# A change to a kernel

A Trainium2 kernel in Tile. Each change is traced through the code before it is run; then its result is given, and at the end why.

## The inputs

From the reference program:

~~~python
D_MODEL = 1024
BATCH = 1
SEQ = 2048
DEPTH = 2
N_A_LAYERS = DEPTH // 2
N_B_LAYERS = DEPTH - N_A_LAYERS
SSM_EXPAND = 2
D_INNER = SSM_EXPAND * D_MODEL
SSM_HEAD_DIM = 64
SSM_HEADS = D_INNER // SSM_HEAD_DIM
SSM_GROUPS = 4
SSM_STATE = 128
CONV_WIDTH = 4
CHUNK = 256
CONV_DIM = D_INNER + 2 * SSM_GROUPS * SSM_STATE
SSM_IN_DIM = D_INNER + CONV_DIM + SSM_HEADS
MLA_HEADS = 16
QK_NOPE = 64
QK_ROPE = 32
V_HEAD = 64
Q_LORA = 384
KV_LORA = 256
ROPE_BASE = 10000.0
Q_BLOCK = 128
MLA_IN_DIM = Q_LORA + MLA_HEADS * V_HEAD
EPS = 1e-6
kernel_name = "yoco_mamba2_mla_hybrid"
~~~

The reference program's inputs, by name, type and shape:

~~~text
x: float32 [1, 2048, 1024]
positions: int32 [1, 2048]
g_pre: float32 [2, 1024]
ssm_w_in: float32 [1, 1024, 5152]
ssm_conv_w: float32 [1, 4, 3072]
ssm_conv_b: float32 [1, 3072]
ssm_dt_bias: float32 [1, 32]
ssm_A_log: float32 [1, 32]
ssm_D: float32 [1, 32]
ssm_g_out: float32 [1, 2048]
ssm_w_out: float32 [1, 2048, 1024]
kv_g_in: float32 [1024]
kv_w_down: float32 [1024, 288]
kv_g_latent: float32 [256]
kv_w_up: float32 [256, 2048]
mla_w_in: float32 [1, 1024, 1408]
mla_g_q: float32 [1, 384]
mla_w_uq: float32 [1, 384, 1536]
mla_w_out: float32 [1, 1024, 1024]
g_final: float32 [1024]
~~~

## The kernel

This version passes the check below.

~~~python
from contextlib import ExitStack
import numpy as np
import concourse.bass as bass
import concourse.tile as tile
from concourse import mybir
from concourse._compat import with_exitstack
F32 = mybir.dt.float32
F32R = mybir.dt.float32r
BF16 = mybir.dt.bfloat16
I32 = mybir.dt.int32
AF = mybir.ActivationFunctionType
ALU = mybir.AluOpType
AX = mybir.AxisListType
PSUM = bass.MemoryType.PSUM
DRAM = bass.MemoryType.DRAM
P = 128
T = 2048
D = 1024
DI = 2048
G = 4
H = 32
NH = 16
EPS = 1e-6
TB = 512
NB = T // TB
KD = D // P
NEG = -1.0e30
WRAW = 3
WSP = 7
NHT = 7
NP = 44
LAG = 20
DEPTH = 2
CREDIT = {1: ("TV",), 2: ("", "TVTV"), 3: ("", "TV", "TVTV"), 4: ("", "TV", "", "TVTVTV")}
MAGIC = 12582912.0
TWO_PI = 6.283185307179586
PI_LO = 3.1415925
INV = [
    1.0, 0.5623413324356079, 0.3162277638912201, 0.17782793939113617,
    0.10000000149011612, 0.05623413249850273, 0.03162277489900589, 0.017782794311642647,
    0.009999999776482582, 0.005623413249850273, 0.003162277629598975, 0.0017782794311642647,
    0.0010000000474974513, 0.000562341301701963, 0.0003162277571391314, 0.00017782794020604342,
]
C1, C2, C3 = 6.28125, 1.93500518798828125e-3, 3.01991598196e-7
class Net:
    def __init__(self, tc, a):
        self.tc, self.nc, self.a = tc, tc.nc, a
        self.n = 0
        self.lag = 4
    def name(self, s):
        self.n += 1
        return f"{s}_{self.n}"
    def t(self, pool, tag, shape, dt=F32, bufs=None):
        return pool.tile(shape, dt, name=self.name(tag), tag=tag, bufs=bufs)
    def mm3(self, out, l_hi, l_lo, r_hi, r_lo, start, stop):
        mm = self.nc.tensor.matmul
        mm(out, l_hi, r_hi, start=start, stop=False)
        mm(out, l_hi, r_lo, start=False, stop=False)
        mm(out, l_lo, r_hi, start=False, stop=stop)
    def split(self, hi, lo, src, scale=None):
        nc = self.nc
        if scale is None:
            nc.scalar.activation(hi, src, AF.Copy)
            nc.vector.tensor_tensor(lo, src, hi.bitcast(F32), ALU.subtract)
        else:
            nc.scalar.activation(hi, src, AF.Copy, scale=scale)
            nc.vector.scalar_tensor_tensor(lo, src, scale, hi.bitcast(F32), ALU.mult, ALU.subtract)
    def wunit(self, src, n, scale=None):
        raw = self.t(self.wp, "wraw", [P, TB], bufs=WRAW)
        self.nc.sync.dma_start(raw[:, :n], src)
        w = self.t(self.wp, "wsp", [P, 2, TB], F32R, bufs=WSP)
        self.split(w[:, 0, :n], w[:, 1, :n], raw[:, :n], scale)
        return w
    def rsqrt(self, pool, ms, n):
        v = self.nc.vector
        x = self.t(pool, "rsx", [P, 4])[:, :n]
        v.tensor_scalar(x, ms, EPS, None, ALU.add)
        b = self.t(pool, "rsb", [P, 4], I32)[:, :n]
        v.tensor_scalar(b, x.bitcast(I32), 1, None, ALU.logical_shift_right)
        y = self.t(pool, "rsy", [P, 4], bufs=6)[:, :n]
        v.tensor_scalar(y.bitcast(I32), b, -1, 0x5F3759DF, ALU.mult, ALU.add)
        for _ in range(3):
            s = self.t(pool, "rss", [P, 4])[:, :n]
            v.tensor_tensor(s, y, y, ALU.mult)
            q = self.t(pool, "rsq", [P, 4])[:, :n]
            v.scalar_tensor_tensor(q, x, -0.5, s, ALU.mult, ALU.mult)
            y2 = self.t(pool, "rsy", [P, 4], bufs=6)[:, :n]
            v.scalar_tensor_tensor(y2, q, 1.5, y, ALU.add, ALU.mult)
            y = y2
        return y
    def rows_rms(self, tiles, junk, width):
        nc = self.nc
        ms = self.t(self.sm, "ms", [P, 4])
        for i, (x, j) in enumerate(zip(tiles, junk)):
            nc.scalar.activation(j, x, AF.Square, scale=float(width) ** -0.5,
                                 accum_out=ms[:, i:i + 1])
        return self.rsqrt(self.sm, ms[:, :len(tiles)], len(tiles))
    def transposed(self, tiles, k, tag="tr"):
        ps = self.t(self.pp, tag, [P, TB])
        for i, x in enumerate(tiles):
            self.nc.tensor.transpose(ps[:, i * P:(i + 1) * P], x[:, k * P:(k + 1) * P], self.ident)
        return ps
    def constants(self, cp):
        nc, a = self.nc, self.a
        self.ident = cp.tile([P, P], F32, name="ident")
        self.triu = cp.tile([P, P], F32, name="triu")
        nc.sync.dma_start(self.ident, a["c_ident"])
        nc.sync.dma_start(self.triu, a["c_triu"])
    def mamba(self, ctx):
        tc, nc, a = self.tc, self.nc, self.a
        cp = ctx.enter_context(tc.tile_pool(name="fc", bufs=1))
        self.wp = ctx.enter_context(tc.tile_pool(name="wp", bufs=4))
        self.sp = ctx.enter_context(tc.tile_pool(name="sp", bufs=2))
        self.sm = ctx.enter_context(tc.tile_pool(name="sm", bufs=4))
        self.pp = ctx.enter_context(tc.tile_pool(name="pp", bufs=2, space=PSUM))
        self.fd = ctx.enter_context(tc.tile_pool(name="fd", bufs=2, space=DRAM))
        def const(name, shape, src):
            t = cp.tile(shape, F32, name=name)
            nc.sync.dma_start(t, src)
            return t
        self.ones = cp.tile([P, P], F32, name="ones")
        nc.vector.memset(self.ones, 1.0)
        self.g0 = const("g0", [P, KD], a["g_pre0"])
        self.go = const("go", [P, 16], a["ssm_g_out"])
        cw = const("cw", [P, 24 * 4], a["conv_w"])
        cb = const("cb", [P, 24], a["conv_b"])
        self.cw = cp.tile([P, 24 * 4], F32, name="cwh")
        self.cb = cp.tile([P, 24], F32, name="cbh")
        nc.vector.tensor_scalar(self.cw, cw, 0.5, None, ALU.mult)
        nc.vector.tensor_scalar(self.cb, cb, 0.5, None, ALU.mult)
        self.dtb = const("dtb", [P, H], a["ssm_dt_bias"].partition_broadcast(P))
        self.ea = const("ea", [P, H], a["ssm_A_log"].partition_broadcast(P))
        nc.scalar.activation(self.ea, self.ea, AF.Exp)
        self.Dsk = const("Dsk", [P, H], a["ssm_D"].partition_broadcast(P))
        self.halo = cp.tile([P, 24, 3], F32, name="halo")
        nc.vector.memset(self.halo, 0.0)
        wdt = self.t(self.wp, "wraw", [P, TB], bufs=WRAW)
        nc.sync.dma_start(wdt[:, :KD * H].rearrange("p (k c) -> p k c", k=KD),
                          a["ssm_w_in"][:, DI + 3072:].rearrange("(k p) c -> p k c", p=P))
        self.wdt = cp.tile([P, 2, KD * H], F32R, name="wdt")
        self.split(self.wdt[:, 0, :], self.wdt[:, 1, :], wdt[:, :KD * H])
        self.state = [None] * G
        self.xT, self.dtv, self.conv, self.sz, self.yT, self.rr, self.hs = {}, {}, {}, {}, {}, {}, {}
        items = [(b, g) for b in range(NB) for g in range(G)]
        for part in (self.prep(0), self.steps(0), self.xbc(0, 0), self.zgate(0, 0)):
            for _ in part:
                pass
        for n, (b, g) in enumerate(items):
            parts, total = [], 0
            if n:
                parts.append(self.outp(*items[n - 1]))
                total += 8
            if n + 1 < len(items):
                if g == G - 1:
                    parts += [self.prep(b + 1), self.steps(b + 1)]
                    total += 5
                parts += [self.xbc(*items[n + 1]), self.zgate(*items[n + 1])]
                total += 24
            scan, done, step = self.ssd(b, g), 0, 0
            for part in parts:
                for _ in part:
                    step += 1
                    while done * total < 12 * step and done < 12:
                        next(scan, None)
                        done += 1
            for _ in scan:
                pass
        for _ in self.outp(*items[-1]):
            pass
    def prep(self, b):
        nc = self.nc
        xT = [self.t(self.sp, "xT", [P, 2, TB], F32R, bufs=9) for _ in range(KD)]
        for half in range(2):
            t0 = b * TB + half * 256
            xs = [self.t(self.sp, "h", [P, D], bufs=NHT) for _ in range(2)]
            for i in range(2):
                nc.sync.dma_start(xs[i], self.a["x"][t0 + i * P:t0 + (i + 1) * P, :])
            r = self.rows_rms(xs, [self.t(self.sp, "big", [P, D], bufs=2) for _ in xs], D)
            for i in range(2):
                nc.vector.tensor_scalar(xs[i], xs[i], r[:, i:i + 1], None, ALU.mult)
            cols = slice(half * 256, half * 256 + 256)
            for k in range(KD):
                ps = self.transposed(xs, k)
                self.split(xT[k][:, 0, cols], xT[k][:, 1, cols], ps[:, :256], self.g0[:, k:k + 1])
                if k % 4 == 3:
                    yield
        self.xT[b] = xT
    def xbc(self, b, g):
        nc, w_in, xT = self.nc, self.a["ssm_w_in"], self.xT[b]
        outs = []
        for chans, tag, bufs in (([16 + g, 20 + g], "BC", 4), ([4 * g + j for j in range(4)], "xs", 8)):
            banks = [self.t(self.pp, "mm", [P, TB], bufs=4) for _ in chans]
            for k in range(KD):
                rows = slice(k * P, (k + 1) * P)
                if tag == "BC":
                    raw = self.t(self.wp, "wraw", [P, TB], bufs=WRAW)
                    both = w_in[rows, DI + DI:DI + DI + 1024].rearrange("p (n q c) -> p n q c", n=2, q=G)
                    nc.sync.dma_start(raw[:, :256].rearrange("p (n c) -> p n c", n=2),
                                      both[:, :, g, :])
                    w = self.t(self.wp, "wsp", [P, 2, TB], F32R, bufs=WSP)
                    self.split(w[:, 0, :256], w[:, 1, :256], raw[:, :256])
                else:
                    w = self.wunit(w_in[rows, DI + g * 512:DI + (g + 1) * 512], 512)
                for i in range(len(chans)):
                    s = slice(i * P, (i + 1) * P)
                    self.mm3(banks[i], w[:, 0, s], w[:, 1, s], xT[k][:, 0, :], xT[k][:, 1, :],
                             k == 0, k == KD - 1)
                yield
            for i, ch in enumerate(chans):
                raw = self.t(self.sp, "craw", [P, TB + 3], bufs=2)
                nc.gpsimd.tensor_copy(raw[:, 0:3], self.halo[:, ch, :])
                nc.scalar.activation(raw[:, 3:], banks[i], AF.Copy)
                nc.gpsimd.tensor_copy(self.halo[:, ch, :], raw[:, TB:TB + 3])
                acc = self.t(self.sp, "cacc", [P, TB], bufs=2)
                wk = [self.cw[:, 4 * ch + k:4 * ch + k + 1] for k in range(4)]
                nc.scalar.activation(acc, raw[:, 0:TB], AF.Identity, scale=wk[0], bias=self.cb[:, ch:ch + 1])
                for k in range(1, 4):
                    nc.vector.scalar_tensor_tensor(acc, raw[:, k:k + TB], wk[k], acc, ALU.mult, ALU.add)
                o = self.t(self.sp, tag, [P, TB], bufs=bufs)
                nc.scalar.activation(o, acc, AF.Tanh)
                nc.vector.scalar_tensor_tensor(o, o, 1.0, acc, ALU.add, ALU.mult)
                outs.append(o)
        self.conv[b, g] = outs
    def zgate(self, b, g):
        nc, xT = self.nc, self.xT[b]
        banks = [self.t(self.pp, "mm", [P, TB], bufs=4) for _ in range(4)]
        for k in range(KD):
            w = self.wunit(self.a["ssm_w_in"][k * P:(k + 1) * P, g * 512:(g + 1) * 512], 512)
            for i in range(4):
                s = slice(i * P, (i + 1) * P)
                self.mm3(banks[i], xT[k][:, 0, s], xT[k][:, 1, s], w[:, 0, :], w[:, 1, :],
                         k == 0, k == KD - 1)
            yield
        out = []
        for i in range(4):
            sz = self.t(self.sp, "sz", [P, TB], bufs=5)
            nc.scalar.activation(sz, banks[i], AF.Tanh, scale=0.5)
            nc.vector.scalar_tensor_tensor(sz, sz, 1.0, banks[i], ALU.add, ALU.mult)
            out.append(sz)
        self.sz[b, g] = out
    def outp(self, b, g):
        nc, a, t0 = self.nc, self.a, b * TB
        if g == 0:
            self.hs[b] = [self.t(self.sp, "h", [P, D], bufs=NHT) for _ in range(4)]
            for i in range(4):
                nc.sync.dma_start(self.hs[b][i], a["x"][t0 + i * P:t0 + (i + 1) * P, :])
        hs, yT, rr = self.hs[b], self.yT.pop((b, g)), self.rr.pop((b, g))
        for n in range(2):
            banks = [self.t(self.pp, "mm", [P, TB], bufs=4) for _ in range(4)]
            for j in range(4):
                r0 = g * 512 + j * P
                w = self.wunit(a["ssm_w_out"][r0:r0 + P, n * 512:(n + 1) * 512], 512,
                               self.go[:, 4 * g + j:4 * g + j + 1])
                for i in range(4):
                    self.mm3(banks[i], yT[i][:, 0, j, :], yT[i][:, 1, j, :], w[:, 0, :], w[:, 1, :],
                             j == 0, j == 3)
                if j < 3:
                    yield
            for i in range(4):
                hv = hs[i][:, n * 512:(n + 1) * 512]
                nc.vector.scalar_tensor_tensor(hv, banks[i], rr[:, i:i + 1], hv, ALU.mult, ALU.add)
            yield
        if g == G - 1:
            for i in range(4):
                nc.sync.dma_start(self.h_d[t0 + i * P:t0 + (i + 1) * P, :], hs[i])
                if "dbg_h" in a:
                    nc.sync.dma_start(a["dbg_h"][t0 + i * P:t0 + (i + 1) * P, :], hs[i])
    def steps(self, b):
        nc, v, xT = self.nc, self.nc.vector, self.xT[b]
        ps = self.t(self.pp, "tr", [P, TB])
        for k in range(KD):
            h = slice(k * H, (k + 1) * H)
            self.mm3(ps[0:H, :], self.wdt[:, 0, h], self.wdt[:, 1, h], xT[k][:, 0, :], xT[k][:, 1, :],
                     k == 0, k == KD - 1)
        wk = [self.t(self.sp, "big", [P, D], bufs=2) for _ in range(2)]
        rt = wk[1][0:H, 512:1024]
        nc.scalar.activation(rt, ps[0:H, :], AF.Copy)
        ps = self.t(self.pp, "tr", [P, TB])
        for c in range(4):
            nc.tensor.transpose(ps[:, c * H:(c + 1) * H], rt[:, c * P:(c + 1) * P], self.ident[0:H, 0:H])
        raw, e, q, p, dA, cT = (wk[0][:, n * P:n * P + P] for n in range(6))
        def tmp(tag):
            return self.t(self.sp, tag, [P, P])
        def b4(x):
            return x.unsqueeze(1).to_broadcast([P, 4, H])
        def v4(x):
            return x.rearrange("p (c h) -> p c h", c=4)
        v.tensor_tensor(v4(raw), v4(ps[:, :P]), b4(self.dtb), ALU.add)
        v.scalar_tensor_tensor(e, raw, -1.0, raw, ALU.mult, ALU.max)
        nc.scalar.activation(e, e, AF.Exp, scale=-1.0)
        v.tensor_scalar(q, e, 2.0, None, ALU.add)
        v.reciprocal(q, q)
        v.tensor_tensor(e, e, q, ALU.mult)
        v.tensor_tensor(q, e, e, ALU.mult)
        v.tensor_scalar(p, q, 2.0 / 17, 2.0 / 15, ALU.mult, ALU.add)
        for n in (13, 11, 9, 7, 5, 3, 1):
            v.tensor_tensor(p, p, q, ALU.mult)
            v.tensor_scalar(p, p, 2.0 / n, None, ALU.add)
        v.tensor_tensor(p, p, e, ALU.mult)
        dt = tmp("d_dt")
        v.scalar_tensor_tensor(dt, raw, 0.0, p, ALU.max, ALU.add)
        v.tensor_tensor(v4(dA), v4(dt), b4(self.ea), ALU.mult)
        ps = self.t(self.pp, "tr", [P, TB])
        nc.tensor.matmul(ps[:, 0:P], self.triu, dA, start=True, stop=True)
        nc.tensor.matmul(ps[:, P:2 * P], self.ones, dA, start=True, stop=True)
        nc.tensor.matmul(ps[:, 2 * P:3 * P], dA, self.triu, start=True, stop=True)
        cum, ecum, dec, wend = tmp("d_cum"), tmp("d_ecum"), tmp("d_dec"), tmp("d_wend")
        nc.scalar.activation(cum, ps[:, 0:P], AF.Copy)
        nc.scalar.activation(ecum, cum, AF.Exp, scale=-1.0)
        nc.scalar.activation(dec, ps[:, P:2 * P], AF.Exp, scale=-1.0)
        v.tensor_tensor(wend, ps[:, P:2 * P], cum, ALU.subtract)
        nc.scalar.activation(wend, wend, AF.Exp, scale=-1.0)
        v.tensor_tensor(wend, wend, dt, ALU.mult)
        v.tensor_copy(cT, ps[:, 2 * P:3 * P])
        d = self.fd.tile([P, P], F32, name=self.name("cumT"), tag="cumT")
        nc.sync.dma_start(d, cT)
        self.dtv[b] = dt, cum, ecum, dec, wend, d
        yield
    def ssd(self, b, g):
        nc, v, act = self.nc, self.nc.vector, self.nc.scalar.activation
        dt, cum, ecum, dec, wend, cumT = self.dtv[b]
        BT, CT, *xs = self.conv.pop((b, g))
        szs = self.sz.pop((b, g))
        ms = self.t(self.sm, "ms", [P, 4])
        self.yT[b, g] = []
        def v8(x):
            return x.rearrange("p (h d) -> p h d", h=8)
        for c in range(4):
            s = slice(c * P, (c + 1) * P)
            h0 = c * H + g * 8
            def heads(x):
                return x[:, h0:h0 + 8].unsqueeze(2).to_broadcast([P, 8, 64])
            first = b == 0 and c == 0
            last = b == NB - 1 and c == 3
            E = self.t(self.sp, "big", [P, D], bufs=2).rearrange("p (h t) -> p h t", h=8)
            nc.sync.dma_start(E.rearrange("p h t -> p (h t)"),
                              cumT[h0:h0 + 8, :].rearrange("h t -> (h t)").partition_broadcast(P))
            pb = self.t(self.pp, "tr", [P, TB])
            nc.tensor.transpose(pb[:, 0:P], BT[:, s], self.ident)
            nc.tensor.matmul(pb[:, P:2 * P], BT[:, s], CT[:, s], start=True, stop=True)
            Bt = self.t(self.sp, "Bt", [P, P], bufs=2)
            act(Bt, pb[:, 0:P], AF.Copy)
            CB = self.t(self.sp, "CB", [P, P], bufs=2)
            v.tensor_tensor(CB, pb[:, P:2 * P], self.triu, ALU.mult)
            for h in range(8):
                v.tensor_scalar(E[:, h, :], E[:, h, :], cum[:, h0 + h:h0 + h + 1], 0.0, ALU.subtract, ALU.max)
            act(E, E, AF.Exp, scale=-1.0)
            v.tensor_tensor(E, E, CB.unsqueeze(1).to_broadcast([P, 8, P]), ALU.mult)
            yield
            px = self.t(self.pp, "tr", [P, TB])
            for j in range(4):
                nc.tensor.transpose(px[:, j * P:(j + 1) * P], xs[j][:, s], self.ident)
            Xd = self.t(self.sp, "Xd", [P, TB], bufs=2)
            v.tensor_tensor(v8(Xd), v8(px), heads(dt), ALU.mult)
            Xw = self.t(self.sp, "Xw", [P, TB], bufs=2)
            y = self.t(self.sp, "y", [P, TB], bufs=3)
            for h in range(8):
                hc = slice(h * 64, (h + 1) * 64)
                act(Xw[:, hc], px[:, hc], AF.Copy, scale=wend[:, h0 + h:h0 + h + 1])
                act(y[:, hc], px[:, hc], AF.Copy, scale=self.Dsk[:, g * 8 + h:g * 8 + h + 1])
            yi = self.t(self.pp, "yy", [P, TB])
            for h in range(8):
                hc = slice(h * 64, (h + 1) * 64)
                nc.tensor.matmul(yi[:, hc], E[:, h, :], Xd[:, hc], start=True, stop=True)
            v.tensor_tensor(y, y, yi, ALU.add)
            if not first:
                pi = self.t(self.pp, "yy", [P, TB])
                nc.tensor.matmul(pi, CT[:, s], self.state[g], start=True, stop=True)
                t = self.t(self.sp, "yt", [P, TB], bufs=2)
                v.tensor_tensor(v8(t), v8(pi), heads(ecum), ALU.mult)
                v.tensor_tensor(y, y, t, ALU.add)
            if not last:
                pst = self.t(self.pp, "yy", [P, TB])
                nc.tensor.matmul(pst, Bt, Xw, start=True, stop=True)
                if first:
                    st = self.state[g] = self.t(self.sp, f"st{g}", [P, TB], bufs=1)
                    v.tensor_copy(st, pst)
                else:
                    st = self.state[g]
                    v.tensor_tensor(v8(st), v8(st), heads(dec), ALU.mult)
                    v.tensor_tensor(st, st, pst, ALU.add)
            yield
            v.tensor_tensor(y, y, szs[c], ALU.mult)
            junk = self.t(self.sp, "yt", [P, TB], bufs=2)
            act(junk, y, AF.Square, scale=0.5 * 512.0 ** -0.5, accum_out=ms[:, c:c + 1])
            ps = self.t(self.pp, "tr", [P, TB])
            for j in range(4):
                nc.tensor.transpose(ps[:, j * P:(j + 1) * P], y[:, j * P:(j + 1) * P], self.ident)
            u = self.t(self.sp, "yT", [P, 2, 4, P], F32R, bufs=5)
            self.split(u[:, 0], u[:, 1], ps.rearrange("p (j t) -> p j t", j=4))
            self.yT[b, g].append(u)
            yield
        r = self.rsqrt(self.sm, ms, 4)
        rr = self.t(self.sm, "rr", [P, 4])
        v.tensor_scalar(rr, r, 0.5, None, ALU.mult)
        self.rr[b, g] = rr
    def mla(self, ctx):
        tc, nc, a = self.tc, self.nc, self.a
        cp = ctx.enter_context(tc.tile_pool(name="mc", bufs=1))
        self.wp = ctx.enter_context(tc.tile_pool(name="mw", bufs=4))
        self.sp = ctx.enter_context(tc.tile_pool(name="msp", bufs=2))
        self.sm = ctx.enter_context(tc.tile_pool(name="msm", bufs=4))
        self.pp = ctx.enter_context(tc.tile_pool(name="mpp", bufs=2, space=PSUM))
        def const(name, shape, src):
            t = cp.tile(shape, F32, name=name)
            nc.sync.dma_start(t, src)
            return t
        self.g1 = const("g1", [P, KD], a["g_pre1"])
        self.gk = const("gk", [P, KD], a["kv_g_in"])
        self.gkl = const("gkl", [P, 2], a["kv_g_latent"])
        self.gqs = const("gq", [P, 3], a["mla_g_q"])
        nc.vector.tensor_scalar(self.gqs, self.gqs, 96.0 ** -0.5, None, ALU.mult)
        self.inv = const("invf", [P, 1], a["c_inv"])
        self.halfpi = cp.tile([P, 1], F32, name="halfpi")
        nc.vector.memset(self.halfpi, TWO_PI / 4)
        for b in range(NB):
            self.mla_in(b)
    def normed(self, b):
        nc = self.nc
        hs = []
        for i in range(4):
            h = self.t(self.sp, "h", [P, D], bufs=6)
            r0 = b * TB + i * P
            nc.sync.dma_start(h, self.h_d[r0:r0 + P, :])
            hs.append(h)
        r = self.rows_rms(hs, [self.t(self.sp, "junk", [P, D], bufs=2) for _ in hs], D)
        for i in range(4):
            nc.vector.tensor_scalar(hs[i], hs[i], r[:, i:i + 1], None, ALU.mult)
        out = []
        for k in range(KD):
            ps = self.transposed(hs, k)
            u = self.t(self.sp, "hT", [P, 2, TB], F32R, bufs=13)
            self.split(u[:, 0, :], u[:, 1, :], ps)
            out.append((u[:, 0, :], u[:, 1, :]))
        return out
    def rope_tables(self, b):
        nc, v = self.nc, self.nc.vector
        pi = self.t(self.sp, "rk", [P, TB], I32, bufs=2)
        nc.sync.dma_start(pi, self.a["positions"][b * TB:(b + 1) * TB].partition_broadcast(P))
        ang = self.t(self.sp, "cs", [P, TB], bufs=3)
        v.tensor_copy(ang, pi)
        v.tensor_scalar(ang, ang, self.inv[:, 0:1], None, ALU.mult)
        k = self.t(self.sp, "rk", [P, TB], bufs=2)
        v.tensor_scalar(k, ang, 1.0 / TWO_PI, MAGIC, ALU.mult, ALU.add)
        v.tensor_scalar(k, k, MAGIC, None, ALU.subtract)
        for c in (C1, C2, C3):
            v.scalar_tensor_tensor(ang, k, -c, ang, ALU.mult, ALU.add)
        v.tensor_scalar(ang, ang, PI_LO, -PI_LO, ALU.min, ALU.max)
        cos = self.t(self.sp, "cs", [P, TB], bufs=3)
        v.scalar_tensor_tensor(cos, ang, -1.0, ang, ALU.mult, ALU.max)
        nc.scalar.activation(cos, cos, AF.Sin, scale=-1.0, bias=self.halfpi)
        nc.scalar.activation(ang, ang, AF.Sin)
        return cos, ang
    def rope(self, p1, p2, cos, sin, d1, d2, n, t0):
        nc, v = self.nc, self.nc.vector
        for pa, fa, pb, fb, op, d in ((p1, cos, p2, sin, ALU.subtract, d1), (p1, sin, p2, cos, ALU.add, d2)):
            x = self.t(self.sp, "rx", [P, TB], bufs=3)
            y = self.t(self.sp, "ry", [P, TB], bufs=2)
            v.tensor_tensor(x[:n], pa[:n], fa[:n], ALU.mult)
            v.tensor_tensor(y[:n], pb[:n], fb[:n], ALU.mult)
            v.tensor_tensor(x[:n], x[:n], y[:n], op)
            u = self.t(self.sp, "ev", [P, 2, TB], F32R, bufs=5)
            self.split(u[:n, 0, :], u[:n, 1, :], x[:n])
            nc.sync.dma_start(d[:, :, t0:t0 + TB], u[:n].bitcast(F32))
    def token_gemm(self, hT, w, n, width):
        banks = [self.t(self.pp, "mm", [P, TB], bufs=4) for _ in range(4)]
        for k in range(n):
            u = w(k)
            for i in range(4):
                s = slice(i * P, (i + 1) * P)
                self.mm3(banks[i][:, :width], hT[k][0][:, s], hT[k][1][:, s],
                         u[:, 0, :width], u[:, 1, :width], k == 0, k == n - 1)
        return banks
    def chan_gemm(self, xT, w, n):
        banks = [self.t(self.pp, "mm", [P, TB], bufs=4) for _ in range(4)]
        for k in range(n):
            u = w(k)
            for i in range(4):
                s = slice(i * P, (i + 1) * P)
                self.mm3(banks[i], u[:, 0, s], u[:, 1, s], xT[k][0], xT[k][1],
                         k == 0, k == n - 1)
        return banks
    def latent(self, banks, width, total, gain, tags):
        nc = self.nc
        raw = [self.t(self.sp, "lraw", [P, D], bufs=4) for _ in range(4)]
        for i in range(4):
            nc.scalar.activation(raw[i][:, :total], banks[i][:, :total], AF.Copy)
        r = self.rows_rms([x[:, :width] for x in raw], [x[:, 512:512 + width] for x in raw], width)
        nrm = [x[:, 512:512 + width] for x in raw]
        for i in range(4):
            nc.vector.tensor_scalar(nrm[i], raw[i][:, :width], r[:, i:i + 1], None, ALU.mult)
        out = []
        for k in range(width // P):
            ps = self.transposed(nrm, k)
            u = [self.t(self.sp, t, [P, TB], F32R, bufs=n) for t, n in tags]
            self.split(u[0], u[1], ps, gain[:, k:k + 1])
            out.append(u)
        return out, raw
    def mla_in(self, b):
        nc, a, v = self.nc, self.a, self.nc.vector
        t0 = b * TB
        hT = self.normed(b)
        cos, sin = self.rope_tables(b)
        banks = self.token_gemm(
            hT, lambda k: self.wunit(a["kv_w_down"][k * P:(k + 1) * P, :], 288, self.gk[:, k:k + 1]), KD, 288)
        cT, raw = self.latent(banks, 256, 288, self.gkl, (("clat", 4), ("clat", 4)))
        pk = []
        for j in range(2):
            ps = self.t(self.pp, "tr", [P, TB])
            for i in range(4):
                nc.tensor.transpose(ps[0:16, i * P:(i + 1) * P], raw[i][:, 256 + 16 * j:272 + 16 * j], self.ident)
            pk.append(ps)
        self.rope(pk[0], pk[1], cos, sin, self.kr_d[0:16], self.kr_d[16:32], 16, t0)
        w_in = a["mla_w_in"]
        banks = self.token_gemm(
            hT, lambda k: self.wunit(w_in[k * P:(k + 1) * P, 0:384], 384, self.g1[:, k:k + 1]), KD, 384)
        qT, _ = self.latent(banks, 384, 384, self.gqs, (("qlat", 6), ("qlat", 6)))
        for n in range(2):
            c0 = 384 + n * 512
            banks = self.chan_gemm(
                hT, lambda k: self.wunit(w_in[k * P:(k + 1) * P, c0:c0 + 512], 512, self.g1[:, k:k + 1]), KD)
            for i in range(4):
                sz = self.t(self.sp, "sz", [P, TB], bufs=5)
                nc.scalar.activation(sz, banks[i], AF.Tanh, scale=0.5)
                v.scalar_tensor_tensor(sz, sz, 1.0, banks[i], ALU.add, ALU.mult)
                r0 = n * 512 + i * P
                nc.sync.dma_start(self.gate_d[r0:r0 + P, t0:t0 + TB], sz)
        for n in range(2):
            banks = self.chan_gemm(
                cT, lambda k: self.wunit(a["kv_w_up"][k * P:(k + 1) * P, n * 512:(n + 1) * 512], 512), 2)
            for i in range(4):
                u = self.t(self.sp, "ev", [P, 2, TB], F32R, bufs=5)
                self.split(u[:, 0, :], u[:, 1, :], banks[i])
                r0 = n * 512 + i * P
                nc.sync.dma_start(self.kn_d[r0:r0 + P, :, t0:t0 + TB], u.bitcast(F32))
        for n in range(2):
            banks = self.token_gemm(
                cT, lambda k: self.wunit(a["kv_w_up"][k * P:(k + 1) * P, 1024 + n * 512:1536 + n * 512], 512), 2, 512)
            for i in range(4):
                u = self.t(self.sp, "ev", [P, 2, TB], F32R, bufs=5)
                uv = u.rearrange("p a b -> p (a b)").rearrange("p (h s d) -> p h s d", h=8, s=2)
                self.split(uv[:, :, 0, :], uv[:, :, 1, :], banks[i].rearrange("p (h d) -> p h d", h=8))
                nc.sync.dma_start(self.v_d[t0 + i * P:t0 + (i + 1) * P, n * 1024:(n + 1) * 1024],
                                  u.rearrange("p a b -> p (a b)").bitcast(F32))
        for n in range(3):
            banks = self.chan_gemm(
                qT, lambda k: self.wunit(a["mla_w_uq"][k * P:(k + 1) * P, n * 512:(n + 1) * 512], 512), 3)
            if n < 2:
                for i in range(4):
                    u = self.t(self.sp, "ev", [P, 2, TB], F32R, bufs=5)
                    self.split(u[:, 0, :], u[:, 1, :], banks[i])
                    r0 = n * 512 + i * P
                    nc.sync.dma_start(self.qn_d[r0:r0 + P, :, t0:t0 + TB], u.bitcast(F32))
            else:
                for i in range(2):
                    self.rope(banks[i], banks[2 + i], cos, sin, self.q1_d[i * P:(i + 1) * P],
                              self.q2_d[i * P:(i + 1) * P], P, t0)
    def attention(self, ctx):
        tc, nc, a, v = self.tc, self.nc, self.a, self.nc.vector
        cp = ctx.enter_context(tc.tile_pool(name="ac", bufs=1))
        hp = ctx.enter_context(tc.tile_pool(name="hp", bufs=2))
        sp = ctx.enter_context(tc.tile_pool(name="asp", bufs=2))
        pp = ctx.enter_context(tc.tile_pool(name="app", bufs=1, space=PSUM))
        idb = cp.tile([P, P], BF16, name="idb")
        v.tensor_copy(idb, self.ident)
        mk = cp.tile([P, 256], BF16, name="mk")
        mf = cp.tile([P, P], F32, name="mf")
        nc.sync.dma_start(mf, a["c_mask"])
        v.tensor_copy(mk[:, 0:P], mf)
        v.memset(mk[:, P:], NEG)
        def load(h, n):
            ts = slice(n * TB, (n + 1) * TB)
            Q = self.t(hp, "Q", [96, 2, TB], F32R, bufs=4)
            K = self.t(hp, "K", [96, 2, TB], F32R, bufs=8)
            V = self.t(hp, "V", [P, 4, P], F32R, bufs=8)
            nc.gpsimd.dma_start(K[0:64], self.kn_d[h * 64:(h + 1) * 64, :, ts])
            nc.gpsimd.dma_start(K[64:96], self.kr_d[:, :, ts])
            nc.gpsimd.dma_start(Q[0:64], self.qn_d[h * 64:(h + 1) * 64, :, ts])
            nc.gpsimd.dma_start(Q[64:80], self.q1_d[h * 16:(h + 1) * 16, :, ts])
            nc.gpsimd.dma_start(Q[80:96], self.q2_d[h * 16:(h + 1) * 16, :, ts])
            nc.gpsimd.dma_start(V, self.v_d[ts, h * P:(h + 1) * P].rearrange("(k p) d -> p k d", p=P))
            return Q, K, V
        def scores(h, qb, st):
            tiles[h, qb] = load(h, qb)
            Q = tiles[h, qb][0]
            late = []
            for j in range(4):
                qs = slice(j * P, (j + 1) * P)
                kv = qb * TB + (256 if j < 2 else 512)
                nb = -(-kv // TB)
                mx = self.t(sp, "mx", [P, 4], bufs=4)
                banks = []
                for n in range(nb):
                    if late:
                        late.pop(0)()
                    w = min(TB, kv - n * TB)
                    s = self.t(pp, "S", [P, TB], bufs=4)
                    K = tiles[h, n][1]
                    self.mm3(s[:, :w], Q[:, 0, qs], Q[:, 1, qs], K[:, 0, :w], K[:, 1, :w], True, n < nb - 1)
                    if n == nb - 1:
                        if j % 2 == 0:
                            nc.tensor.matmul(s[:, w - 256:w], idb, mk, start=False, stop=True)
                        else:
                            nc.tensor.matmul(s[:, w - P:w], idb, mk[:, 0:P], start=False, stop=True)
                    if True:
                        v.tensor_reduce(mx[:, n:n + 1], s[:, :w], AX.X, ALU.max)
                    banks.append((s, w))
                    yield CREDIT[nb][n]
                nm = self.t(sp, "nm", [P, 1], bufs=4)
                if True:
                    v.tensor_reduce(nm, mx[:, :nb], AX.X, ALU.max, negate=True)
                p = []
                sm = self.t(sp, "sm", [P, 4], bufs=4)
                st["P"].append(p)
                def exp(n, j=j, nb=nb, banks=banks, nm=nm, p=p, sm=sm):
                    s, w = banks[n]
                    if True:
                        x = self.t(sp, "Pr", [P, TB], bufs=NP)
                        nc.scalar.activation(x[:, :w], s[:, :w], AF.Exp, bias=nm, accum_out=sm[:, n:n + 1])
                        p.append(x)
                    if n == nb - 1:
                        v.tensor_reduce(sums[h][:, 4 * qb + j:4 * qb + j + 1], sm[:, :nb], AX.X, ALU.add)
                late += [lambda n=n, f=exp: f(n) for n in range(nb)]
            for f in late:
                f()
        def turn(h, qb, kb, st):
            jj = kb - 4 * qb
            j0 = 0 if jj <= 0 else min(jj, 2)
            pt = self.t(pp, "PT", [P, TB], bufs=3)
            for j in range(j0, 4):
                nc.tensor.transpose(pt[:, j * P:(j + 1) * P],
                                    st["P"][j][kb // 4][:, kb % 4 * P:kb % 4 * P + P], self.ident)
            u = self.t(sp, "PTs", [P, 2, TB], F32R, bufs=5)
            c = slice(j0 * P, TB)
            self.split(u[:, 0, c], u[:, 1, c], pt[:, c])
            return u, c
        def values(h, qb, kb, st, u, c):
            V = tiles[h, kb // 4][2]
            if kb == 0:
                st["O"] = self.t(pp, "O", [P, TB], bufs=1)
            nk = 4 * qb + 4
            nc.tensor.matmul(st["O"][:, c], V[:, kb % 4, :], u[:, 0, c], start=kb == 0, stop=False)
            nc.tensor.matmul(st["O"][:, c], V[:, kb % 4, :], u[:, 1, c], start=False, stop=kb == nk - 1)
            if kb == nk - 1:
                finish(h, qb, st)
        def finish(h, qb, st):
            o = self.t(sp, "Os", [P, TB], bufs=3)
            nc.scalar.activation(o, st["O"], AF.Copy)
            for half in range(2):
                nc.sync.dma_start(self.o_d[half, h * 64:(h + 1) * 64, qb * TB:(qb + 1) * TB],
                                  o[half * 64:(half + 1) * 64, :])
            if qb == NB - 1:
                ri = self.t(sp, "ri", [P, 16], bufs=2)
                v.reciprocal(ri, sums[h])
                v.tensor_scalar(ri, ri, 0.5, None, ALU.mult)
                ps = self.t(pp, "PT", [P, TB], bufs=3)
                nc.tensor.transpose(ps[:16, 0:P], ri, self.ident)
                r = self.t(sp, "rT", [16, P], bufs=2)
                nc.scalar.activation(r, ps[:16, 0:P], AF.Copy)
                nc.sync.dma_start(self.ri_d[h].rearrange("(j q) -> j q", q=P), r)
        jobs = [(h, qb) for h in range(NH) for qb in range(NB)]
        tiles = {}
        states = [{"P": []} for _ in jobs]
        sums = {}
        def ahead():
            for n, (h, qb) in enumerate(jobs):
                if qb == 0:
                    sums[h] = self.t(sp, "sum", [P, 16], bufs=3)
                yield from scores(h, qb, states[n])
        units = [(h, qb, kb, states[n]) for n, (h, qb) in enumerate(jobs) for kb in range(4 * qb + 4)]
        held = []
        def work(what):
            if what == "T" and units:
                a = units.pop(0)
                held.append((a, turn(*a)))
            elif what == "V" and held and (len(held) > DEPTH or not units):
                a, (u, c) = held.pop(0)
                values(*a, u, c)
        step = 0
        for credit in ahead():
            step += 1
            if step > LAG:
                for what in credit:
                    work(what)
        while units or held:
            work("T")
            work("V")
    def back(self, ctx):
        tc, nc, a, v = self.tc, self.nc, self.a, self.nc.vector
        cp = ctx.enter_context(tc.tile_pool(name="bc", bufs=1))
        self.wp = ctx.enter_context(tc.tile_pool(name="bw", bufs=2))
        self.sp = ctx.enter_context(tc.tile_pool(name="bsp", bufs=2))
        self.sm = ctx.enter_context(tc.tile_pool(name="bsm", bufs=4))
        self.pp = ctx.enter_context(tc.tile_pool(name="bpp", bufs=2, space=PSUM))
        gf = cp.tile([P, D], F32, name="gf")
        nc.sync.dma_start(gf, a["g_final"].partition_broadcast(P))
        w = []
        for k in range(KD):
            row = []
            for n in range(2):
                raw = self.t(self.wp, "wraw", [P, TB])
                nc.sync.dma_start(raw, a["mla_w_out"][k * P:(k + 1) * P, n * 512:(n + 1) * 512])
                u = cp.tile([P, 2, TB], F32R, name=f"wo{k}_{n}")
                self.split(u[:, 0, :], u[:, 1, :], raw)
                row.append(u)
            w.append(row)
        for b in range(NB):
            hs = []
            for i in range(4):
                r0 = b * TB + i * P
                h = self.t(self.sp, "h", [P, D], bufs=6)
                nc.sync.dma_start(h, self.h_d[r0:r0 + P, :])
                hs.append(h)
            oT = []
            ts = slice(b * TB, (b + 1) * TB)
            for k in range(KD):
                rows = slice(k * P, (k + 1) * P)
                o = self.t(self.sp, "o", [P, TB], bufs=3)
                o2 = self.t(self.sp, "o2", [P, TB], bufs=3)
                gt = self.t(self.sp, "gt", [P, TB], bufs=3)
                rb = self.t(self.sp, "rb", [P, TB], bufs=3)
                nc.sync.dma_start(o, self.o_d[0, rows, ts])
                nc.sync.dma_start(o2, self.o_d[1, rows, ts])
                nc.sync.dma_start(gt, self.gate_d[rows, ts])
                for j in range(2):
                    nc.sync.dma_start(rb[j * 64:(j + 1) * 64], self.ri_d[2 * k + j, ts].partition_broadcast(64))
                v.tensor_tensor(o, o, o2, ALU.add)
                v.tensor_tensor(gt, gt, rb, ALU.mult)
                v.tensor_tensor(o, o, gt, ALU.mult)
                u = self.t(self.sp, "oT", [P, 2, TB], F32R, bufs=10)
                self.split(u[:, 0, :], u[:, 1, :], o)
                oT.append(u)
            for n in range(2):
                banks = [self.t(self.pp, "mm", [P, TB], bufs=6) for _ in range(4)]
                for k in range(KD):
                    for i in range(4):
                        s = slice(i * P, (i + 1) * P)
                        self.mm3(banks[i], oT[k][:, 0, s], oT[k][:, 1, s], w[k][n][:, 0, :], w[k][n][:, 1, :],
                                 k == 0, k == KD - 1)
                for i in range(4):
                    hv = hs[i][:, n * 512:(n + 1) * 512]
                    v.tensor_tensor(hv, hv, banks[i], ALU.add)
            junk = [self.t(self.sp, "junk", [P, D]) for _ in range(4)]
            r = self.rows_rms(hs, junk, D)
            for i in range(4):
                r0 = b * TB + i * P
                v.scalar_tensor_tensor(hs[i], hs[i], r[:, i:i + 1], gf, ALU.mult, ALU.mult)
                nc.sync.dma_start(a["out"][r0:r0 + P, :], hs[i])
    def run(self):
        tc = self.tc
        with ExitStack() as whole:
            cp = whole.enter_context(tc.tile_pool(name="const", bufs=1))
            dp = whole.enter_context(tc.tile_pool(name="dram", bufs=1, space=DRAM))
            self.constants(cp)
            self.h_d = dp.tile([T, D], F32, name="h_d")
            self.gate_d = dp.tile([D, T], F32, name="gate_d")
            self.o_d = dp.tile([2, D, T], F32, name="o_d")
            self.ri_d = dp.tile([NH, T], F32, name="ri_d")
            self.qn_d = dp.tile([1024, 2, T], F32, name="qn_d")
            self.q1_d = dp.tile([256, 2, T], F32, name="q1_d")
            self.q2_d = dp.tile([256, 2, T], F32, name="q2_d")
            self.kn_d = dp.tile([1024, 2, T], F32, name="kn_d")
            self.kr_d = dp.tile([32, 2, T], F32, name="kr_d")
            self.v_d = dp.tile([T, 2048], F32, name="v_d")
            for part in (self.mamba, self.mla, self.attention, self.back):
                with ExitStack() as ctx:
                    if part == self.attention:
                        ctx.enter_context(tc.manual_schedule(engines={mybir.EngineType.PE}))
                    part(ctx)
def layout(x, positions, g_pre, ssm_w_in, ssm_conv_w, ssm_conv_b, ssm_dt_bias, ssm_A_log, ssm_D,
           ssm_g_out, ssm_w_out, kv_g_in, kv_w_down, kv_g_latent, kv_w_up, mla_w_in, mla_g_q,
           mla_w_uq, mla_w_out, g_final):
    def cols(v):
        return np.asarray(v).reshape(-1, P).T
    i = np.arange(P)
    up = np.asarray(kv_w_up).reshape(256, NH, 2, 64)
    uq = np.asarray(mla_w_uq)[0].reshape(384, NH, 96)
    out = {
        "x": np.asarray(x)[0], "positions": np.asarray(positions)[0],
        "g_pre0": cols(g_pre[0]), "g_pre1": cols(g_pre[1]), "ssm_w_in": np.asarray(ssm_w_in)[0],
        "conv_w": np.asarray(ssm_conv_w)[0].reshape(4, 24, P).transpose(2, 1, 0).reshape(P, 96),
        "conv_b": cols(ssm_conv_b[0]), "ssm_dt_bias": np.asarray(ssm_dt_bias)[0],
        "ssm_A_log": np.asarray(ssm_A_log)[0], "ssm_D": np.asarray(ssm_D)[0],
        "ssm_g_out": cols(ssm_g_out[0]), "ssm_w_out": np.asarray(ssm_w_out)[0],
        "kv_g_in": cols(kv_g_in), "kv_w_down": np.asarray(kv_w_down), "kv_g_latent": cols(kv_g_latent),
        "kv_w_up": np.concatenate([up[:, :, 0].reshape(256, 1024), up[:, :, 1].reshape(256, 1024)], axis=1),
        "mla_w_in": np.asarray(mla_w_in)[0], "mla_g_q": cols(mla_g_q[0]),
        "mla_w_uq": np.concatenate([uq[:, :, 0:64].reshape(384, 1024), uq[:, :, 64:80].reshape(384, 256),
                                    uq[:, :, 80:96].reshape(384, 256)], axis=1),
        "mla_w_out": np.asarray(mla_w_out)[0], "g_final": np.asarray(g_final),
        "c_ident": np.eye(P, dtype=np.float32),
        "c_triu": (i[:, None] <= i[None, :]).astype(np.float32),
        "c_mask": np.where(i[:, None] >= i[None, :], 0.0, NEG).astype(np.float32),
        "c_inv": np.tile(np.array(INV, np.float32), P // 16)[:, None],
    }
    return {k: np.ascontiguousarray(v) for k, v in out.items()}
def kernel(**inputs):
    import concourse.bacc as bacc
    from concourse.bass_utils import run_bass_kernel_spmd
    arrays = layout(**inputs)
    nc = bacc.Bacc("TRN2", target_bir_lowering=False, num_devices=1)
    aps = {}
    for k, v in arrays.items():
        aps[k] = nc.dram_tensor(f"in_{k}_dram", v.shape, mybir.dt.from_np(v.dtype), kind="ExternalInput").ap()
    aps["out"] = nc.dram_tensor("out_0_dram", (T, D), F32, kind="ExternalOutput").ap()
    with tile.TileContext(nc, schedule_with_timeline_sim=True) as tc:
        Net(tc, aps).run()
    r = run_bass_kernel_spmd(nc, [{f"in_{k}_dram": v for k, v in arrays.items()}], core_ids=[0])
    return r.results[0]["out_0_dram"].reshape(1, T, D)
~~~

## The check

Each version is built for the chip and then run in the instruction-level simulator with its race detector on. The run must end, and the outputs must be finite and agree with the reference within bounds. A version can fail by a data race, a semaphore race, a deadlock, NaN or inf, wrong values, a read of memory that it has not written, or a refusal by the build. The simulator fills memory that was never written with NaN and refuses most reads of bytes that still belong to an earlier tile. Tile gives a tile its slot at its first write; tiles of one tag take their slots in the order in which the code first writes them, while other ready work may be reordered; a deadlock over slots is found when the kernel is built.

## Change 1, to the kernel above

~~~diff
--- before.py
+++ after.py
@@ -26,8 +26,9 @@
 KD = D // P
 NEG = -1.0e30
 WRAW = 3
+MANUAL = lambda n: (n.attention, n.mamba)
 WSP = 7
-NHT = 7
+NHT = 8
 NP = 44
 LAG = 20
 DEPTH = 2
@@ -140,8 +141,9 @@
         self.wdt = cp.tile([P, 2, KD * H], F32R, name="wdt")
         self.split(self.wdt[:, 0, :], self.wdt[:, 1, :], wdt[:, :KD * H])
         self.state = [None] * G
-        self.xT, self.dtv, self.conv, self.sz, self.yT, self.rr, self.hs = {}, {}, {}, {}, {}, {}, {}
+        self.xn, self.xT, self.dtv, self.conv, self.sz, self.yT, self.rr, self.hs = {}, {}, {}, {}, {}, {}, {}, {}
         items = [(b, g) for b in range(NB) for g in range(G)]
+        self.load_x(0)
         for part in (self.prep(0), self.steps(0), self.xbc(0, 0), self.zgate(0, 0)):
             for _ in part:
                 pass
@@ -151,11 +153,12 @@
                 parts.append(self.outp(*items[n - 1]))
                 total += 8
             if n + 1 < len(items):
-                if g == G - 1:
-                    parts += [self.prep(b + 1), self.steps(b + 1)]
-                    total += 5
                 parts += [self.xbc(*items[n + 1]), self.zgate(*items[n + 1])]
                 total += 24
+            if g == G - 2 and b + 1 < NB:
+                self.load_x(b + 1)
+                parts += [self.prep(b + 1), self.steps(b + 1)]
+                total += 3
             scan, done, step = self.ssd(b, g), 0, 0
             for part in parts:
                 for _ in part:
@@ -167,24 +170,25 @@
                 pass
         for _ in self.outp(*items[-1]):
             pass
+    def load_x(self, b):
+        nc = self.nc
+        self.xn[b] = xs = [self.t(self.sp, "h", [P, D], bufs=NHT) for _ in range(4)]
+        for i in range(4):
+            r0 = b * TB + i * P
+            nc.sync.dma_start(xs[i], self.a["x"][r0:r0 + P, :])
+        r = self.rows_rms(xs, [self.t(self.sp, "yt", [P, D], BF16, bufs=2) for _ in xs], D)
+        for i in range(4):
+            nc.vector.tensor_scalar(xs[i], xs[i], r[:, i:i + 1], None, ALU.mult)
     def prep(self, b):
-        nc = self.nc
-        xT = [self.t(self.sp, "xT", [P, 2, TB], F32R, bufs=9) for _ in range(KD)]
-        for half in range(2):
-            t0 = b * TB + half * 256
-            xs = [self.t(self.sp, "h", [P, D], bufs=NHT) for _ in range(2)]
-            for i in range(2):
-                nc.sync.dma_start(xs[i], self.a["x"][t0 + i * P:t0 + (i + 1) * P, :])
-            r = self.rows_rms(xs, [self.t(self.sp, "big", [P, D], bufs=2) for _ in xs], D)
-            for i in range(2):
-                nc.vector.tensor_scalar(xs[i], xs[i], r[:, i:i + 1], None, ALU.mult)
-            cols = slice(half * 256, half * 256 + 256)
-            for k in range(KD):
-                ps = self.transposed(xs, k)
-                self.split(xT[k][:, 0, cols], xT[k][:, 1, cols], ps[:, :256], self.g0[:, k:k + 1])
-                if k % 4 == 3:
-                    yield
-        self.xT[b] = xT
+        xs = self.xn.pop(b)
+        self.xT[b] = []
+        for k in range(KD):
+            ps = self.transposed(xs, k)
+            u = self.t(self.sp, "xT", [P, 2, TB], F32R, bufs=8)
+            self.split(u[:, 0, :], u[:, 1, :], ps, self.g0[:, k:k + 1])
+            self.xT[b].append(u)
+            if k % 4 == 3:
+                yield
     def xbc(self, b, g):
         nc, w_in, xT = self.nc, self.a["ssm_w_in"], self.xT[b]
         outs = []
@@ -272,13 +276,13 @@
             h = slice(k * H, (k + 1) * H)
             self.mm3(ps[0:H, :], self.wdt[:, 0, h], self.wdt[:, 1, h], xT[k][:, 0, :], xT[k][:, 1, :],
                      k == 0, k == KD - 1)
-        wk = [self.t(self.sp, "big", [P, D], bufs=2) for _ in range(2)]
-        rt = wk[1][0:H, 512:1024]
+        wk = self.t(self.sp, "big", [P, D], bufs=2)
+        rt = self.t(self.sp, "yt", [H, TB], bufs=2)
         nc.scalar.activation(rt, ps[0:H, :], AF.Copy)
         ps = self.t(self.pp, "tr", [P, TB])
         for c in range(4):
             nc.tensor.transpose(ps[:, c * H:(c + 1) * H], rt[:, c * P:(c + 1) * P], self.ident[0:H, 0:H])
-        raw, e, q, p, dA, cT = (wk[0][:, n * P:n * P + P] for n in range(6))
+        raw, e, q, p, dA, cT = (wk[:, n * P:n * P + P] for n in range(6))
         def tmp(tag):
             return self.t(self.sp, tag, [P, P])
         def b4(x):
@@ -764,7 +768,7 @@
             self.v_d = dp.tile([T, 2048], F32, name="v_d")
             for part in (self.mamba, self.mla, self.attention, self.back):
                 with ExitStack() as ctx:
-                    if part == self.attention:
+                    if part in MANUAL(self):
                         ctx.enter_context(tc.manual_schedule(engines={mybir.EngineType.PE}))
                     part(ctx)
 def layout(x, positions, g_pre, ssm_w_in, ssm_conv_w, ssm_conv_b, ssm_dt_bias, ssm_A_log, ssm_D,
~~~

### Trace

1. The diff, hunk by hunk.
 - `MANUAL` names two parts. `NHT` goes 7 to 8 (tag "h", 4096 bytes per partition each).
 - `self.xn` is added, and `load_x(0)` runs before `prep(0)`.
 - `prep(b+1)` and `steps(b+1)` move from item (b,3) to the end of the parts of item (b,2). `load_x(b+1)` goes in front of them, and the step count for them is 3 instead of 5.
 - `load_x` fills four "h" tiles, with BF16 [P,1024] junk in tag "yt".
 - `prep` is rewritten: "xT" goes 9 to 8 slots, and there is one 512-wide transpose group per k.
 - `steps` takes one "big" tile and puts `rt` in "yt".
 - `run` puts `mamba` under `manual_schedule` for PE.

2. Names and space. `part in MANUAL(self)` compares bound methods, which are equal for the same function and object. `xn[b]` is written in `load_x(b)` before `self.xn.pop(b)`. SBUF: "h" gains 4096 bytes and "xT" loses 4096. A "yt" slot stays at 2048 bytes, because 1024 BF16 and 512 F32 elements are equal. The growth is zero.

3. Does the BF16 junk harm the norm? The output is only discarded. The sum goes to `accum_out=ms[:, i:i + 1]`, an F32 tile, and the Trainium skill's page on ScalarE activation tables says the accumulator output adds the fp32 results. Four junk tiles on two slots are write-only, so each is free after its one activation.

4. Is "xT" safe at 8 slots? In item (b,2) the parts run in order: `outp(b,1)`, `xbc(b,3)`, `zgate(b,3)`, `prep(b+1)`. `zgate(b,3)` is the last reader of `xT[b]`, so all eight slots free before `prep(b+1)` writes. `xbc(b+1,0)` runs in item (b,3) and finds `xT[b+1]` complete.

5. Is "h" safe at 8? `load_x(0)` takes 4, `hs[0]` takes 4 in item (0,1), and `load_x(1)` in item (0,2) reuses the four that `prep(0)` finished with. `hs[1]` in item (1,1) finds the four of `hs[0]`, last read in `outp(0,3)` during item (1,0), free. At most 8 are live.

6. "big" and the `d_*` tags. During `steps`, one E may be live plus one `wk`: 2 of 2. The `d_*` tags have two slots, for `dtv[b]` and `dtv[b+1]`; `dtv[b-1]` ended with item (b-1,3). `rt` is written and read inside one `steps` call, so "yt" is free for the scan.

7. The pacing of item (b,2). The total is 8+24+3 = 35, and the yields are 8 + 16 + 8 + 2 + 1 = 35. At step 32, before `zgate` evacuates, 12*32 = 384 gives 11 scan segments. Segments 3, 6 and 9 have read `szs[0..2]`; `szs[3]` is live, and four new "sz" tiles make 5 of 5. That just fits.

8. Now PE order. Under `manual_schedule` on PE the matmuls and transposes follow the order of the code; what that call does is not printed, so this is taken from its name and its engine set. Before the change the scheduler could run `outp` matmuls ahead of stalled scan transposes. Question: does code order on PE need a slot that only a later PE instruction frees?

9. "yT" has `bufs=5`. `outp` reads all four tiles of the previous item until n=1, j=3, so they free only after its last matmuls, between the 7th yield and the 8th. In an ordinary item (total 32), step 7 gives 12*7 = 84, so 3 segments: only u0 has been written, 4+1 = 5. With total 35 step 7 also gives 3. These items are sound.

10. The last item, n=15, (3,3). `n + 1 < len(items)` is false and `g == G - 2` is false, so the only part is `outp(3,2)` and `total` is 8. The loop `while done * total < 12 * step and done < 12` gives:
 - step 1: done 2; step 2: done 3 (u0 takes the fifth "yT" slot)
 - step 3: done 5; step 4: done 6 (u1)
 - step 5: done 8; step 6: done 9 (u2)
 - step 7: done 11 (segments 10 and 11).
 Steps 5, 6 and 7 are the yields after n=1, j=0, 1, 2. The j=3 matmuls come after segment 11.

11. Slots there. The old four "yT" tiles plus u0 fill all five. The split of u1 begins with `nc.scalar.activation(hi, src, AF.Copy)`, whose `hi` is u1, so it cannot be placed. Its source `ps` of tag "tr" stays live. PE itself goes on: segment 7 (`pb`) and segment 8 (`px`) use the other "tr" slot, and the matmuls for j=0 and j=1 run.

12. Segment 9 transposes y into a new "tr" tile, the second and last slot (`pp` has `bufs=2`, and "tr" gives no count). u2 follows u1 in its tag and waits too. Both "tr" slots are now held by `ps` tiles that wait for "yT" slots.

13. Segment 10 starts chunk 3: `nc.tensor.transpose(pb[:, 0:P], BT[:, s], self.ident)` needs a "tr" slot. In code order this transpose precedes the n=1, j=3 matmuls `self.mm3(banks[i], yT[i][:, 0, j, :], ...)`. Those matmuls free the old "yT" tiles, which would let u1 and u2 be written, which would free "tr". The circle is closed: PE transpose, "tr" slot, split of u1, "yT" slot, PE matmul behind that transpose.

14. Can another engine break it? The ACT and DVE work for u1 can be reordered, but no reordering makes a sixth "yT" slot, and no other reader holds those tiles. The "mm" banks are not involved: n=0 was evacuated before step 4, and its DVE work waits on nothing in the circle. The passing version had the same pacing with PE free to run j=3 before segment 10, so it escaped.

15. Other tags in that item: "big", "y", "Bt" and "xs" have room. No unordered access turned up, since Tile places the waits and the moved reads follow their writes.

16. Weighing. Sizes, slot lifetimes, operands and values in the rewritten norm and transposes hold. The certain fault, given code order on PE, is the circle over "yT" and "tr" in the last mamba item, which the build should report as a deadlock. The remaining doubt is how strictly `manual_schedule` holds PE to the order of the code.

Verdict before the run: it deadlocks (chance of passing: 10 in 100).

### Result

The version deadlocked.

~~~text
DeadlockException: Deadlock detected!
Tile yT_2971_15332 (needed by I-15333, InstActivation from kernel.py::64) is waiting for a slot of tag 'yT' of pool 'sp' (bufs=5); all of that tag's slots are held by yT_2787_14371, yT_2820_14551, yT_2861_14777, yT_2907_15035, yT_2952_15220.
Tile tr_2998_15466 (needed by I-15467, InstMatmult from kernel.py::343) is waiting for a slot of tag 'tr' of pool 'pp' (bufs=2); all of that tag's slots are held by tr_2970_15327, tr_2993_15439.
Tile wsp_3047_15697 (needed by I-15698, InstActivation from kernel.py::67) is waiting for a slot of tag 'wsp' of pool 'wp' (bufs=7); all of that tag's slots are held by wsp_3009_15525, wsp_3031_15587, wsp_3033_15604, wsp_3035_15621, wsp_3037_15638, wsp_3043_15663, wsp_3045_15680.
If the tiles on a line above must be live at the same time, raise bufs= for their tag or give some of them another tag.
  line 810, in kernel: with tile.TileContext(nc, schedule_with_timeline_sim=True) as tc:
~~~

## Trying a fix

Steps 10 to 13 found it. `yT_2971` is u1 of item (3,3), behind four old tiles and u0 (`yT_2952`); `tr_2970` and `tr_2993` feed u1 and u2; `tr_2998` is chunk 3's `pb`. The `wsp` line follows from that. Pacing must place `outp`'s last matmuls earlier.

~~~diff
--- before.py
+++ after.py
@@ -155,4 +155,6 @@
             if n + 1 < len(items):
                 parts += [self.xbc(*items[n + 1]), self.zgate(*items[n + 1])]
+                total += 24
+            else:
                 total += 24
             if g == G - 2 and b + 1 < NB:
~~~

The last item now counts 32, so step 7 gives 3 scan segments: only u0 joins the four old `yT` tiles, and the j=3 matmuls are issued before u1 is needed. The other nine segments run in the loop after the parts. No tile, slot or operand changes. The earlier items reached their end in the failing build. What remains is a fault in later parts or in the simulated run that the deadlock hid. Chance of passing: 88 in 100.

The patched version passed the check.

The run confirms that pacing alone breaks the circle: `n.mamba` stays under `manual_schedule`, and `total` is the only thing altered. It cures the fault, though the patched version was not run on a chip. By step 7 of the last item 3 scan segments are interleaved with `outp(3,2)` instead of 11. A sixth "yT" slot would also break the circle by the slot count, if another tag gave up the 4096 bytes per partition it takes, which no run tested.

## Why change 1 failed

The rule, from the message and the code: on an engine held to code order, an instruction that needs a slot of a full tag must not precede the readers that free it, whether it needs the slot directly or through a stalled copy. Before the change `manual_schedule` covered the attention part alone, so in mamba PE was likely free to run the j=3 matmuls ahead of the stalled transpose.

On a chip. The build stops while the instructions are being ordered, so no program exists and nothing reaches a chip.

The trace in hindsight. The trace's forecast was right. Steps 8 to 14 decided it, and the last item's segment counts 2, 3, 5, 6, 8, 9, 11 recount correctly.

Step 8 rested on a guess, that `manual_schedule` holds PE to code order. The message fits that order, and so does the pass of the patched version, which keeps the call and moves only the segments; that settles the doubt left in step 16. Step 14's reason why the earlier kernel escaped, the same pacing with PE free to run j=3 first, is likely and not isolated by a run. Step 15 did not list the tag wsp, whose seven full slots follow from the stopped PE queue and add no second cause.

To carry over. When a change fixes an engine's order over interleaved generators, replay the pacing loop for each different total and list of parts, the smallest total first. Check that no instruction needing a slot of a full tag, directly or through a stalled copy, stands before the readers that would free it.
